# A change to a kernel

A Trainium2 kernel in raw Bass. Each change is traced through the code before it is run; then its result is given, and at the end why.

## The inputs

From the reference program:

~~~python
D_MODEL = 1024
BATCH = 1
SEQ = 256
DEPTH = 2
GROUP_WIDTH = D_MODEL // 4
HEAD_DIM = 64
N_FOX_HEADS = GROUP_WIDTH // HEAD_DIM
N_DIL_HEADS = GROUP_WIDTH // HEAD_DIM
N_DIFF_HEADS = GROUP_WIDTH // HEAD_DIM
DIFF_HALF = HEAD_DIM // 2
S5_CH = 16
S5_GROUPS = GROUP_WIDTH // S5_CH
S5_STATE = 64
BLOCK = 128
DIL_PAIRS = ((128, 1), (512, 4), (2048, 16))
REL_BUCKETS = 32
REL_MAX_EXACT = REL_BUCKETS // 2
REL_MAX_DIST = 2048
N_KEYS = 128
N_EXPERTS = N_KEYS * N_KEYS
PEER_HEADS = 8
PEER_TOPK = 16
PEER_QDIM = 256
PEER_CHUNK = 128
RMS_EPS = 1e-6
SPLIT_SIZES = [GROUP_WIDTH, GROUP_WIDTH, GROUP_WIDTH, N_FOX_HEADS,
               GROUP_WIDTH, GROUP_WIDTH, GROUP_WIDTH,
               GROUP_WIDTH, GROUP_WIDTH, GROUP_WIDTH,
               GROUP_WIDTH]
SPLIT_POINTS = [int(v) for v in np.cumsum(SPLIT_SIZES)[:-1]]
IN_WIDTH = int(sum(SPLIT_SIZES))
kernel_name = "hybrid_fox_dilated_diff_s5_peer"
~~~

The reference program's inputs, by name, type and shape:

~~~text
x: float32 [1, 256, 1024]
w_in: float32 [2, 1024, 2564]
b_forget: float32 [2, 4]
w_out: float32 [2, 1024, 1024]
norm_mix: float32 [2, 1024]
norm_ffn: float32 [2, 1024]
fox_q_norm: float32 [2, 64]
fox_k_norm: float32 [2, 64]
dil_q_norm: float32 [2, 64]
dil_k_norm: float32 [2, 64]
diff_q_norm: float32 [2, 32]
diff_k_norm: float32 [2, 32]
diff_lambda: float32 [2, 4, 32]
diff_out_norm: float32 [2, 64]
rel_bias: float32 [32, 8]
s5_a_re: float32 [2, 16, 64]
s5_a_im: float32 [2, 16, 64]
s5_log_dt: float32 [2, 16]
s5_b_re: float32 [2, 16, 64, 16]
s5_b_im: float32 [2, 16, 64, 16]
s5_c_re: float32 [2, 16, 16, 64]
s5_c_im: float32 [2, 16, 16, 64]
s5_d: float32 [2, 16, 16]
s5_glu_w: float32 [2, 256, 256]
s5_glu_b: float32 [2, 256]
peer_wq: float32 [2, 1024, 2048]
peer_keys: float32 [2, 8, 2, 128, 128]
peer_u: float32 [2, 16384, 1024]
peer_v: float32 [2, 16384, 1024]
~~~

## The kernel

This version passes the check below. Parts that the changes do not touch are left out, as marked.

~~~python
import math
from contextlib import ExitStack
import numpy as np
import concourse.bass as bass
from concourse import mybir
ALU = mybir.AluOpType
ACT = mybir.ActivationFunctionType
AX = mybir.AxisListType.X
F32 = mybir.dt.float32
U32 = mybir.dt.uint32
P = 128
D = 1024
SEQ = 256
NB = SEQ // P
DEPTH = 2
KC = D // P
GW = D // 4
HD = 64
NH = GW // HD
DH = HD // 2
S5_G, S5_C, S5_N = 16, 16, 64
NJ = S5_G * S5_N // P
BUCKETS, MAX_EXACT, MAX_DIST = 32, 16, 2048
NK = 128
NE = NK * NK
PH, TOPK = 8, 16
HP = 2 * PH
SLOTS = PH * TOPK
EPS = 1e-6
NEG = -1.0e30
RING_G = 4
RING = 2 * RING_G
# ... lines 33 to 45 stand in the diff
KEY_GROUPS = (2, 0, 1)
KEYS_DONE = (5, 8, 11)
OUT_CUTS = (0, 3, 6, KC)
# ... lines 49 to 51 left out
R_BF = 384
R_LAM = 388
# ... lines 54 to 56 left out
R_W = 1032
# ... lines 58 to 61 left out
C_GAIN = 662
# ... lines 63 to 66 left out
S_CI = S_CR + GW
S_W = S_CI + GW
# ... lines 69 to 81 left out
        self.eng, self.sem, self.n = eng, sem, 0
# ... lines 83 to 86 left out
    def free(self, ins):
        ins.then_inc(self.sem, 1)
        self.n += 1
    def join(self):
        self.eng.wait_ge(self.sem, self.n)
def plan_steps():
    project = [[f"project {k}", f"project {k + 1}"] for k in range(0, KC, 2)]
    start = [["rows 0", "square 0"], ["mean 0"] + project[0], project[1], project[2], ["row"] + project[3] + ["z"]]
    middle = [["s5 in", "lam", "qk sums"],
              ["bu", "qk scale 0"],
              ["keys 0", "turn back 0"],
              ["logits 0", "softmax 0", "turn back 1"],
              ["logits 2", "differ 0", "scan 0"],
              ["weights 0", "keys 1", "softmax 1", "scan 1"],
# ... lines 101 to 119 left out
    def do(names, n):
        for name in names:
            word = name.rsplit(" ", 1)
            if word[-1].isdigit():
# ... lines 124 to 132 stand in the diff
             ["project 0", "project 1", "project 2", "pairs 1", "ids 1"],
             ["project 3", "project 4", "project 5", "pairs 2", "ids 2"],
             ["row", "project 6", "project 7", "pairs 3", "ids 3", "z"]]
# ... lines 136 to 158 left out
def trunk(nc, x_in, w_in, w_out, row_in, gain_ffn, s5_in, glu_w, peer_wq, keys_t, table_u, table_v,
          rel_bias, const_in, bucket_in, out):
    ctx = ExitStack()
    with ctx:
        def sb(name, shape, dt=F32):
            return ctx.enter_context(nc.sbuf_tensor(name, shape, dt))
        def sem(name):
            return ctx.enter_context(nc.semaphore(name))
        ring_u = sb("ring_u", [P, RING, D])
        ring_v = sb("ring_v", [P, RING, D])
        W = sb("W", [P, 16384])
        x = sb("x", [P, NB, D])
        h = sb("h", [P, NB, D])
        hT = sb("hT", [P, KC, P])
        zq = sb("zq", [P, ZQ_W])
        zkv = sb("zkv", [P, NB, KV_W])
        bias = sb("bias", [P, 2 * NH, SEQ])
        cst = sb("cst", [P, C_W])
        row = sb("row", [P, R_W])
        s5t = sb("s5t", [P, 3072])
        glu = sb("glu", [P, 2, GW])
        small = sb("small", [P, 768])
        mags = sb("mags", [P, DEPTH, NJ])
        ids = sb("ids", [P, NB, SLOTS], U32)
# ... lines 183 to 185 left out
        weights = sb("weights", [P, RING])
        diag = sb("diag", [P, RING, P])
        junk = sb("junk", [P, D], mybir.dt.bfloat16)
        win = W[:, WIN_AT:WIN_AT + WIN_SLOTS * IN_W].rearrange("p (k n) -> p k n", n=IN_W)
        wout_v = W[:, 8192:16384].rearrange("p (k n) -> p k n", k=KC)
        wq_slots = [W[:, 8192 + 4096 * i:12288 + 4096 * i].rearrange("p (k n) -> p k n", k=KC) for i in range(2)]
# ... lines 192 to 197 stand in the diff
        ones, causal = cst[:, C_ONE:C_ONE + P], cst[:, C_MASK:C_MASK + P]
        hm2, hm4 = cst[:, C_HM2:C_HM2 + 2], cst[:, C_HM4:C_HM4 + 4]
        mixed = h
        def by(ap, n):
            return ap.rearrange("p (n k) -> p n k", k=n)
        cosT, sinT = by(s5t[:, 0:1024], P), by(s5t[:, 1024:2048], P)
        bT = by(s5t[:, 2048:2560], P)
        cR, cI = s5t[:, 2560:2816], s5t[:, 2816:3072]
        pbuf = by(T[:, 0:1024], SEQ)
        um = by(T[:, 0:1024], P)
        pT = by(T[:, 1024:2048], P)
        qm = T[:, 2048:3072]
        kT = T[:, 3072:3584].rearrange("p (i k) -> p i k", k=SEQ)
        ybuf, sbuf, gT = T[:, 3584:3840], T[:, 3840:4096], T[:, 1024:1280]
        s5a, s5b, s5c, s5d = [by(T[:, 4096 + 1024 * i:5120 + 1024 * i], P) for i in range(4)]
        sq = T[:, 4096:5632]
        gain_f = T[0:1, 7168:8192]
        co_sq, skip = T[:, 7168:7424], T[:, 7424:7680]
        v16, i16f, best = by(T[:, 0:256], TOPK), by(T[:, 256:512], TOPK), by(T[:, 512:640], TOPK)
        posf, idf = T[:, 640:768], [T[:, 768:896], T[:, 896:1024]]
        i16, pos = by(T[:, 1024:1280].bitcast(U32), TOPK), by(T[:, 1280:1408].bitcast(U32), TOPK)
        posd = T[:, 1408:1536].bitcast(U32)
        cand = by(T[:, 1536:2048], 2 * P)
        hit = T[:, 2048:2560].rearrange("p (n k a) -> p n k a", k=TOPK, a=TOPK)
        kts, qts, sc2 = by(T[:, 2560:4608], NK), by(T[:, 4608:6656], P), by(T[:, 6656:7168], NK)
        mix_rstd, ffn_rstd = small[:, 8:9], [small[:, 408 + b:409 + b] for b in range(NB)]
        def gain_cols(n, i):
            c0 = C_GAIN + (2 * (n // NB) + i) * KC
# ... lines 226 to 232 stand in the diff
        s5_in_done = [sem(f"s5_in_{n}") for n in range(DEPTH)]
        lines_ps, lines_copied = sem("lines_ps"), sem("lines_copied")
        s5_tabled, s5_out, out_stored = sem("s5_tabled"), sem("s5_out"), sem("out_stored")
        u_in = [sem(f"u_in{i}") for i in range(RING)]
        v_in = [sem(f"v_in{i}") for i in range(RING)]
        dots_done, gelu_done, weights_done, diag_ready, v_used = (
            sem("dots_done"), sem("gelu_done"), sem("weights_done"), sem("diag_ready"), sem("v_used"))
# ... lines 240 to 245 stand in the diff
            sem("keys_load"))
        sumsq, mean_inv, rstd, h_ready = sem("sumsq"), sem("mean_inv"), sem("rstd"), sem("h_ready")
        rows_ps, rows_dve, rows_act = sem("rows_ps"), sem("rows_dve"), sem("rows_act")
        chunk_used, z_ps, z_dve, z_act = sem("chunk_used"), sem("z_ps"), sem("z_dve"), sem("z_act")
        s5_exp, s5_ang, s5_sin, s5_bx, s5_bt_ps = sem("s5_exp"), sem("s5_ang"), sem("s5_sin"), sem("s5_bx"), sem("s5_bt_ps")
        lam_sum, lam_exp = sem("lam_sum"), sem("lam_exp")
        qk_inv, qk_rstd, qk_ready = sem("qk_inv"), sem("qk_rstd"), sem("qk_ready")
        f_bias, f_ln, f_ready = sem("f_bias"), sem("f_ln"), sem("f_ready")
        keys_ps, keys_ready = sem("keys_ps"), sem("keys_ready")
        logit_ps, logit_max, p_exp, p_ready = sem("logit_ps"), sem("logit_max"), sem("p_exp"), sem("p_ready")
        pT_ps, pT_ready, o_ps, o_used = sem("pT_ps"), sem("pT_ready"), sem("o_ps"), sem("o_used")
        co_inv, co_rstd, co_ready = sem("co_inv"), sem("co_rstd"), sem("co_ready")
        uT_ps, um_ready, bu_ps, bu_used = sem("uT_ps"), sem("um_ready"), sem("bu_ps"), sem("bu_used")
        s5_state, y_ps, y_ready, g_ready = sem("s5_state"), sem("y_ps"), sem("y_ready"), sem("g_ready")
        gT_ps, gT_ready, glu_ps, glu_sum, glu_sig, mixed_ready = (
            sem("gT_ps"), sem("gT_ready"), sem("glu_ps"), sem("glu_sum"), sem("glu_sig"), sem("mixed_ready"))
        gain_ps, mT_ps, mT_dve, mT_act, wo_ps, x_ready = sem("gain_ps"), sem("mT_ps"), sem("mT_dve"), sem("mT_act"), sem("wo_ps"), sem("x_ready")
        qT_ps, qT_ready, sc_ps, sc_used = sem("qT_ps"), sem("qT_ready"), sem("sc_ps"), sem("sc_used")
        best_sub, gate_exp, ids_ready, gates_ready = sem("best_sub"), sem("gate_exp"), sem("ids_ready"), sem("gates_ready")
        K_BANK, Q_BANK = (2, 6, 6), (3, 5, 7)
        def o_at(g):
            return ps[:, 3, 0:256] if g == 1 else ps[:, 7, 256:512]
        plan = plan_steps()
        def walk(steps):
# ... lines 270 to 289 stand in the diff
            for n in range(PASSES):
                layer, b = n // NB, n % NB
# ... lines 292 to 340 stand in the diff
                        continue
                    if n and i >= 2:
# ... lines 343 to 348 stand in the diff
            sp.wait_ge(out_stored, 16 * NB)
        @block.scalar
        def _(a):
            step = Order(a, act_step)
            def phases(_, n):
                a.wait_ge(s5_in_done[n], 16)
                a.activation(small[:, 16:24], s5p[n][:, S_DT:S_DT + NJ], ACT.Exp).then_inc(s5_exp, 1)
                a.wait_ge(s5_ang, 2 * n + 1)
                a.activation(mags[:, n, :], small[:, 24:32], ACT.Exp).then_inc(s5_exp, 1)
            def lines_out(n, i):
                a.wait_ge(lines_ps, 1)
                a.activation(line_sb, ps[0:2 * NH, 0, :], ACT.Copy).then_inc(lines_copied, 1)
# ... lines 361 to 368 stand in the diff
                    if n >= NB:
                        a.wait_ge(x_done, n - NB + 1)
                    elif n == 0:
                        a.wait_ge(x_load, 16)
                else:
                    a.wait_ge(x_ready, n + 1)
                if m:
                    a.wait_ge(sumsq, m)
                    a.wait_ge(mean_inv, m)
                a.activation(junk[:, :], x[:, b, :], ACT.Square, accum_out=small[:, 0:1]).then_inc(sumsq, 1)
            def mean(n, i):
                m = 2 * n + i
                a.wait_ge(mean_inv, m + 1)
                a.activation((mix_rstd, ffn_rstd[n % NB])[i], small[:, 4:5], ACT.Sqrt).then_inc(rstd, 1)
            def rows(n, i):
# ... lines 384 to 386 left out
                for k in range(4, KC):
                    a.activation(hT[:, k, :], ps[:, 3 + 2 * i, (k - 4) * P:(k - 3) * P], ACT.Copy,
                                 scale=gain_cols(n, i)[:, k:k + 1]).then_inc(rows_act, 1)
            def layer_row(n, i):
                if n % NB == 0:
                    a.wait_ge(lam_sum, n // NB + 1)
                    a.activation(small[:, 42:44], small[:, 40:42], ACT.Exp).then_inc(lam_exp, 1)
# ... lines 394 to 403 stand in the diff
                    a.wait_ge(ids_ready, 4 * n)
                u2 = T[:, 0:1024].rearrange("p (h j t) -> p h j t", h=2, j=4)
                for j in range(4):
                    a.activation(u2[:, :, j, :], by(ps[:, 2, 0:256], P), ACT.Copy, scale=hm4[:, j:j + 1]).then_inc(um_ready, 1)
            def keys(n, g):
# ... lines 409 to 415 left out
                for j in range(c):
                    a.activation(q4[:, :, j, :], tq, ACT.Copy, scale=hm[:, j:j + 1]).then_inc(keys_ready, 1)
# ... lines 418 to 429 stand in the diff
                a.wait_ge(logit_max, 4 * n + g + 1)
                if 4 * n + g:
# ... lines 432 to 473 left out
            def take_dots(n, i):
# ... lines 475 to 480 left out
                a.activation(acts[:, g * RING_G:(g + 1) * RING_G], dots[:, g * RING_G:(g + 1) * RING_G],
                             ACT.Gelu_apprx_tanh, scale=ffn_rstd[n % NB]).then_inc(gelu_done, 1)
            def weigh(n, i):
# ... lines 484 to 487 left out
                for s in range(g * RING_G, (g + 1) * RING_G):
                    a.activation(diag[:, s, :], ident, ACT.Copy, scale=weights[:, s:s + 1]).then_inc(diag_ready, 1)
            walk({"phases": phases, "lines": lines_out, "tables": tables, "square": square, "mean": mean, "rows": rows,
                  "row": layer_row, "z": z_out, "s5 in": s5_inputs, "keys": keys, "qk sums": qk_sums, "softmax": softmax,
                  "weights": head_weights, "co sums": co_sums, "s5 out": s5_output, "gate rows": gate_rows, "glu": glu_out,
                  "mixed rows": mixed_rows, "query": query, "ids": find_ids, "dots": take_dots, "weigh": weigh})
        @block.vector
# ... lines 495 to 501 stand in the diff
                for part in (PI_A, PI_B, PI_C):
# ... lines 503 to 516 stand in the diff
                at = tables_at[n]
                cosT, sinT, cR, cI = by(at[:, 0:1024], P), by(at[:, 1024:2048], P), at[:, 2560:2816], at[:, 2816:3072]
                v.wait_ge(s5_sin, 2 * n + 2)
                step(v.tensor_tensor(cosT, cosT, cosT, ALU.mult))
# ... lines 521 to 548 left out
                step(v.tensor_tensor(b2, b0, b1, ALU.add))
                step(v.tensor_scalar(bx[:, 1, :, 0, :], b2, hm2[:, 0:1], None, ALU.mult))
                v.tensor_scalar(bx[:, 1, :, 1, :], b2, hm2[:, 1:2], None, ALU.mult).then_inc(s5_bx, 1)
                step(v.tensor_copy(cR, s5p[n][:, S_CR:S_CR + GW]))
# ... lines 553 to 559 stand in the diff
                if m:
                    v.wait_ge(rstd, m)
                step(v.tensor_scalar(small[:, 4:5], small[:, 0:1], 1.0 / D, EPS, ALU.mult, ALU.add))
                v.reciprocal(small[:, 4:5], small[:, 4:5]).then_inc(mean_inv, 1)
            def rows(n, i):
                v.wait_ge(rows_ps, 2 * n + i + 1)
                v.tensor_tensor(hT[:, 0:4, :], by(ps[:, 2 + 2 * i, :], P), bc(gain_cols(n, i)[:, 0:4], 2, P), ALU.mult)\
                    .then_inc(rows_dve, 1)
            def gain(n, i):
# ... lines 569 to 573 left out
            def layer_row(n, i):
# ... lines 575 to 577 left out
                lam = row[:, R_LAM:R_LAM + 128].rearrange("p (a b d) -> p a b d", a=2, b=2)
                prod = small[:, 224:288].rearrange("p (a d) -> p a d", a=2)
                step(v.tensor_tensor(prod, lam[:, :, 0, :], lam[:, :, 1, :], ALU.mult))
                v.reduce_sum(small[:, 40:42], prod, AX).then_inc(lam_sum, 1)
# ... lines 582 to 585 left out
            def lam_out(n, i):
# ... lines 587 to 589 left out
                step(v.tensor_tensor(nlam, small[:, 43:44], small[:, 42:43], ALU.subtract))
                step(v.tensor_tensor(nlam, nlam, row[:, R_LC:R_LC + 1], ALU.subtract))
            nlam = small[:, 44:45]
# ... lines 593 to 630 stand in the diff
                    for a_, src in enumerate((zq[:, GW * g:GW * (g + 1)], zkv[:, b, KEYS + GW * g:KEYS + GW * (g + 1)])):
                        zz = by(src, w)
                        r = rs[:, a_, NH * g:NH * g + heads]
# ... lines 634 to 637 left out
                    for zz, gg in pair:
                        v.tensor_tensor(zz, zz, bc(gg, 1, heads), ALU.mult).then_inc(qk_ready, 1)
# ... lines 640 to 832 left out
        def _(pe):
            pe.wait_ge(cst_in, 16)
            pe.wait_ge(x_load, 16)
            def rows(n, i):
# ... lines 837 to 839 left out
                    pe.wait_ge(mT_act, 2 * n + 2)
                elif n:
                    pe.wait_ge(sc_used, 4 * n - 2)
                    pe.wait_ge(h_ready, n)
                    if n >= NB:
                        pe.wait_ge(x_done, n - NB + 1)
                for k in range(KC):
                    mm = pe.transpose(ps[:, 2 + 2 * i + k // 4, (k % 4) * P:(k % 4 + 1) * P], x[:, b, k * P:(k + 1) * P], ident)
                mm.then_inc(rows_ps, 1)
                if i:
                    pe.wait_ge(ffn_load, 16 * (n + 1))
                    for c in range(2):
                        mm = pe.matmul(ps[:, 2 + c, :], ones[0:1, :], gain_f[:, c * 512:(c + 1) * 512], start=True, stop=True)
# ... lines 853 to 874 stand in the diff
                    if k == KC - 1:
                        mm.then_inc(z_ps, 1)
# ... lines 877 to 884 stand in the diff
            def bu(n, i):
                pe.wait_ge(um_ready, 4 * n + 4)
                if n < NB:
                    pe.wait_ge(s5_tabled, 1)
                else:
                    pe.wait_ge(s5_load, 16 * (n // NB))
                for hf in range(2):
                    for r in range(2):
                        for j in range(4):
                            mm = pe.matmul(ps[:, 4 + 2 * hf + r, j * P:(j + 1) * P], bT[:, 2 * r + hf, :], um[:, 4 * hf + j, :],
                                           start=True, stop=True)
                mm.then_inc(bu_ps, 1)
            def keys(n, k):
# ... lines 898 to 906 left out
                for i in range(2):
                    for s in range(b + 1):
                        c0 = KEYS + GW * g + i * P
# ... lines 910 to 1005 left out
            def mixed_rows(n, i):
# ... lines 1007 to 1013 left out
                for k in range(6 * i, 6 + 2 * i):
                    mm = pe.transpose(ps[:, 4 + k // 4, (k % 4) * P:(k % 4 + 1) * P], mixed[:, n % NB, k * P:(k + 1) * P], ident)
                mm.then_inc(mT_ps, 1)
            def out_rows(n, i):
                if i == 0:
                    pe.wait_ge(mT_dve, n + 1)
                    pe.wait_ge(wout_load, 16 * (n + 1))
                    pe.wait_ge(p_exp, 16 * n + 16)
                pe.wait_ge(mT_act, 2 * n + 1 + i // 2)
                for k in range(OUT_CUTS[i], OUT_CUTS[i + 1]):
                    for c in range(2):
                        mm = pe.matmul(ps[:, 2 + c, :], hT[:, k, :], wout_v[:, k, c * 512:(c + 1) * 512], start=(k == 0), stop=(k == KC - 1))
                if i == 2:
                    mm.then_inc(wo_ps, 1)
            def query(n, q):
                if q == 0:
                    pe.wait_ge(rows_dve, 2 * n + 2)
                    pe.wait_ge(rows_act, 4 * (2 * n + 2))
                elif q >= 2:
                    pe.wait_ge(qT_ready, 4 * n + q - 1)
                pe.wait_ge(wq_in[q % 2], 16 * (2 * n + q // 2 + 1))
                for i in range(4):
                    for k in range(KC):
                        mm = pe.matmul(ps[:, 6 + q % 2, i * P:(i + 1) * P], wq_at(n, q)[:, k, i * P:(i + 1) * P], hT[:, k, :],
                                       start=(k == 0), stop=(k == KC - 1))
                mm.then_inc(qT_ps, 1)
            def score(n, q):
# ... lines 1041 to 1043 left out
                pe.wait_ge(qT_ready, 4 * n + q + 1)
                for i in range(4):
                    mm = pe.matmul(ps[:, 2 + q, i * NK:(i + 1) * NK], qts[:, 4 * q + i, :], kts[:, 4 * q + i, :], start=True, stop=True)
                mm.then_inc(sc_ps, 1)
            def add_rows(n, i):
                m, g = HALVES * n + i, i % 2
                if i == 0:
                    if n:
                        pe.wait_ge(x_done, n)
                    else:
                        pe.wait_ge(s5_tabled, DEPTH)
                for j in range(RING_G):
                    s, k = g * RING_G + j, RING_G * i + j
                    pe.wait_ge(v_in[s], 16 * (m // 2 + 1))
                    pe.wait_ge(diag_ready, RING_G * m + j + 1)
                    for c in range(2):
# ... lines 1060 to 1066 stand in the diff
        def _(gp):
            gp.wait_ge(toep_out, 16)
            gp.wait_ge(s5_out, 16 * (DEPTH - 1))
# ... lines 1070 to 1123 left out
        lam = 0.8 - 0.6 * math.exp(-0.3 * n)
        c[n] = lam, 1.0 - lam, n * NE, 0.0
    return c
def kernel(x, w_in, b_forget, w_out, norm_mix, norm_ffn, fox_q_norm, fox_k_norm, dil_q_norm, dil_k_norm,
# ... lines 1128 to 1131 left out
    L = DEPTH
    rows = np.concatenate([np.asarray(t).reshape(L, -1) for t in (
        fox_q_norm, fox_k_norm, dil_q_norm, dil_k_norm, diff_q_norm, diff_k_norm, diff_out_norm, b_forget,
        diff_lambda, layer_constants(), s5_d, s5_glu_b)], axis=1)
# ... lines 1136 to 1147 left out
    w_in = np.concatenate([parts[i] for i in IN_ORDER], axis=2)
    dt = np.repeat(np.asarray(s5_log_dt)[:, :, None], S5_N, axis=2)
    s5 = np.concatenate([by_state(s5_a_re), by_state(s5_a_im), by_state(dt), by_state(s5_b_re), by_state(s5_b_im),
                         c_blocks(s5_c_re), c_blocks(s5_c_im)], axis=2)
    keys = np.asarray(peer_keys).reshape(L, HP, NK, P).transpose(0, 3, 1, 2)
# ... lines 1153 to 1165 left out
~~~

## The check

Each version is built for the chip and then run in the instruction-level simulator with its race detector on. The run must end, and the outputs must be finite and agree with the reference within bounds. A version can fail by a data race, a semaphore race, a deadlock, NaN or inf, wrong values, a read of memory that it has not written, or a refusal by the build. The simulator fills memory that was never written with NaN and refuses most reads of bytes that still belong to an earlier tile.

## Change 1, to the kernel above

~~~diff
--- before.py
+++ after.py
@@ -33,13 +33,15 @@
 PASSES = DEPTH * NB
 HALVES = SLOTS // RING_G
 IN_SPLIT = [GW, GW, GW, NH, GW, GW, GW, GW, GW, GW, GW]
-IN_ORDER = [0, 4, 7, 10, 3, 1, 5, 8, 2, 6, 9]
+IN_ORDER = [7, 10, 8, 9, 1, 2, 0, 3, 5, 6, 4]
 IN_W = sum(IN_SPLIT)
 SU, FF = 3 * GW, 4 * GW
 ZQ_W = FF + NH
 KV_W = IN_W - ZQ_W
 KEYS, VALS = 0, 3 * GW
-BANK_CUTS = [0, 512, 1024, 1412, 1796, 2180, IN_W]
+BANK_CUTS = [0, 512, 1024, 1536, 1796, 2308, IN_W]
+FIRST_CUTS = (0, 1024, 1796, IN_W)
+TOEP_W = 384
 WIN_SLOTS = 5
 WIN_AT = 2560
 GROUPS = (2, 2, 0, 1)
@@ -124,9 +126,19 @@
                 plan.append((word[0], n, int(word[1])))
             else:
                 plan.append((name, n, 0))
-    first = [["lines"], ["rows 0", "square 0", "phases 0", "tables 0", "phases 1", "mean 0", "tables 1"]] + project + \
-        [["row", "z", "turned 0", "turned 1"]] + middle + \
-        [["score 0", "best 0", "pairs 0", "query 1", "score 1", "ids 0", "query 2", "score 2", "query 3", "score 3"]]
+    first = [["lines", "rows 0", "square 0", "mean 0", "phases 0", "tables 0"],
+             ["columns 0", "columns 1", "columns 2", "columns 3", "z 0", "row"],
+             ["columns 4", "s5 in", "lam", "qk sums 1", "columns 5", "turned 0", "bu", "qk scale 2"],
+             ["keys 0", "turn back 0", "columns 6", "logits 0", "softmax 0", "turn back 1"],
+             ["columns 7", "z 1", "logits 2", "differ 0", "scan 0"],
+             ["weights 0", "columns 8", "softmax 1", "scan 1", "qk sums 2"],
+             ["heads 0", "columns 9", "differ 1", "qk scale 3", "turn on 0"],
+             ["weights 1", "keys 1", "columns 10", "logits 4", "columns 11", "logits 5", "softmax 2", "z 2", "qk sums 3", "turn on 1"],
+             ["weights 2", "heads 1", "inverse 2", "qk scale 1"],
+             ["keys 2", "heads 2", "logits 6", "co sums"]] + middle[10:14] + \
+        [["out 0", "gated", "phases 1"], ["mixed rows 1", "out 1", "out 2", "rows 1", "square 1", "gain"],
+         ["query 0", "tables 1", "turned 1", "mean 1"],
+         ["score 0", "best 0", "pairs 0", "query 1", "score 1", "ids 0", "query 2", "score 2", "query 3", "score 3"]]
     for names in first:
         do(names, 0)
     inner = [["best 1"], ["rows 0", "square 0", "best 2"], ["mean 0", "best 3"],
@@ -192,6 +204,9 @@
         wq_early = [ring_u[:, 4 * i:4 * i + 4, :].rearrange("p a d -> p (a d)").rearrange("p (k n) -> p k n", k=KC) for i in range(2)]
         def wq_at(n, i):
             return wq_early[i] if n == 0 and i < 2 else wq_slots[i % 2]
+        first_at = [t.rearrange("p (k n) -> p k n", k=KC) for t in (
+            W[:, 8192:16384], ring_u[:, :, :].rearrange("p a d -> p (a d)")[:, 0:KC * (FIRST_CUTS[2] - FIRST_CUTS[1])],
+            ring_v[:, :, :].rearrange("p a d -> p (a d)")[:, 0:KC * (FIRST_CUTS[3] - FIRST_CUTS[2])])]
         T = W[:, 0:8192]
         ident, tri = cst[:, C_ID:C_ID + P], cst[:, C_TRI:C_TRI + P]
         triones = cst[:, C_TRI:C_TRI + 2 * P]
@@ -226,7 +241,7 @@
             return cst[:, c0:c0 + KC]
         ps = ctx.enter_context(nc.psum_tensor("ps", [P, 8, 512], F32))
         lines = nc.dram_tensor("lines", [2 * NH, 512], F32, kind="Internal").ap()
-        toep = nc.dram_tensor("toep", [2 * NH, P, 512], F32, kind="Internal").ap()
+        toep = nc.dram_tensor("toep", [2 * NH, P, TOEP_W], F32, kind="Internal").ap()
         s5_dram = nc.dram_tensor("s5_dram", [DEPTH - 1, P, 3072], F32, kind="Internal").ap()
         cst_in, x_load, line_in = sem("cst_in"), sem("x_load"), sem("line_in")
         bias_in, lines_out, toep_out = sem("bias_in"), sem("lines_out"), sem("toep_out")
@@ -240,6 +255,7 @@
         x_done = sem("x_done")
         dve_step, act_step = sem("dve_step"), sem("act_step")
         win_in = [sem(f"win_in{k}") for k in range(WIN_SLOTS)]
+        first_in = [sem(f"first_in{k}") for k in range(KC)]
         wq_in = [sem(f"wq_in{k}") for k in range(2)]
         row_load, s5_load, glu_load, ffn_load, wout_load, keys_load = (
             sem("row_load"), sem("s5_load"), sem("glu_load"), sem("ffn_load"), sem("wout_load"),
@@ -270,20 +286,53 @@
             for name, n, i in plan:
                 if name in steps:
                     steps[name](n, i)
-        line = ring_u[0:BUCKETS + 2, 0, 0:512]
-        tab = ring_u[0:BUCKETS + 2, 2, 0:2 * NH]
-        line_sb = ring_u[0:2 * NH, 3, 0:512]
-        s5p = [ring_v[:, 0, 0:S_W], ring_v[:, 7, 0:S_W]]
-        ang, turns = by(ring_v[:, 1, :], P), by(ring_v[:, 2, :], P)
-        bsc = [ring_v[:, 3, :], h[:, 1, :]]
-        tables_at = [s5t[:, :], ring_v[:, 4:7, :].rearrange("p a n -> p (a n)")]
+        line = ring_u[0:BUCKETS + 2, 7, 0:512]
+        line_sb = ring_u[0:2 * NH, 7, 512:1024]
+        tab = ring_u[0:BUCKETS + 2, 6, 512:512 + 2 * NH]
+        s5p = [T[:, 7168:7168 + S_W], ring_v[:, 7, 0:S_W]]
+        angs = [by(T[:, 1024:2048], P), by(ring_v[:, 0, :], P)]
+        turn_counts = [by(T[:, 2048:3072], P), by(ring_v[:, 1, :], P)]
+        bsc = [T[:, 6144:7168], ring_v[:, 2, :]]
+        tables_at = [s5t[:, :], ring_v[:, 3:6, :].rearrange("p a n -> p (a n)")]
+        def z_bank(n, bank):
+            return (2, 3, 0, 1, 0, 1)[bank] if n == 0 else 2 + bank
+        def z_counts(n, group):
+            return (3 * n + 3, 4 * n + 4) if group is None else (3 * n + (1, 3, 3)[group], 4 * n + (1, 2, 4)[group])
+        QK_HEADS = ((0, 16), (8, 16), (0, 4), (4, 8))
+        def qk_count(n, i):
+            return n + 3 if i == 0 else i
         block = ctx.enter_context(nc.Block())
         @block.sync
         def _(sp):
+            x_rows = x_in.rearrange("(b p) d -> p b d", p=P)
             sp.dma_start(line, bucket_in).then_inc(line_in, 16)
             sp.dma_start(tab, rel_bias).then_inc(line_in, 16)
+            sp.dma_start(x[:, 0, :], x_rows[:, 0, :]).then_inc(x_load, 16)
             sp.dma_start(cst[:, :], const_in).then_inc(cst_in, 16)
-            sp.dma_start(x[:, :, :], x_in.rearrange("(b p) d -> p b d", p=P)).then_inc(x_load, 16)
+            sp.dma_start(s5p[0], s5_in[0]).then_inc(s5_in_done[0], 16)
+            def load_columns(group, rows, k):
+                c0, c1 = FIRST_CUTS[group:group + 2]
+                src = w_in[0, :, c0:c1].rearrange("(k p) n -> p k n", p=P)
+                sp.dma_start(first_at[group][:, rows, :], src[:, rows, :]).then_inc(first_in[k], 16)
+            for k in range(4):
+                load_columns(0, slice(2 * k, 2 * k + 2), k)
+            sp.dma_start(row[:, :], row_in[0].partition_broadcast(P)).then_inc(row_load, 16)
+            sp.wait_ge(lines_copied, 1)
+            sp.dma_start(lines, line_sb).then_inc(lines_out, 16)
+            sp.wait_ge(lines_out, 16)
+            spread = bass.AP(lines.tensor, 0, [[512, 2 * NH], [0, P], [1, TOEP_W]])
+            sp.dma_start(toep, spread).then_inc(toep_out, 16)
+            for k in range(2):
+                load_columns(1, slice(4 * k, 4 * k + 4), 4 + k)
+            sp.wait_ge(toep_out, 16)
+            for i in range(2 * NH):
+                skew = bass.AP(toep.tensor, i * P * TOEP_W + P - 1, [[TOEP_W - 1, P], [1, SEQ]])
+                sp.dma_start(bias[:, i, :], skew).then_inc(bias_in, 16)
+            for k in range(2):
+                load_columns(2, slice(4 * k, 4 * k + 4), 6 + k)
+            sp.dma_start(s5p[1], s5_in[1]).then_inc(s5_in_done[1], 16)
+            sp.dma_start(glu[:, :, :], glu_w[0].rearrange("(k p) n -> p k n", p=P)).then_inc(glu_load, 16)
+            sp.dma_start(x[:, 1, :], x_rows[:, 1, :]).then_inc(x_load, 16)
             def load_chunk(n, k):
                 slot = (k + 2) % WIN_SLOTS
                 sp.dma_start(win[:, slot, :], w_in[n // NB, k * P:(k + 1) * P, :]).then_inc(win_in[slot], 16)
@@ -292,49 +341,32 @@
                 if n:
                     sp.wait_ge(qT_ps, 4 * n)
                     sp.wait_ge(h_ready, n)
-                for k in range(3):
-                    load_chunk(n, k)
-                    if n == 0 and k < DEPTH:
-                        sp.dma_start(s5p[k], s5_in[k]).then_inc(s5_in_done[k], 16)
-                if n:
+                    for k in range(3):
+                        load_chunk(n, k)
                     sp.wait_ge(sc_used, 4 * n)
-                for k in range(3, WIN_SLOTS):
-                    load_chunk(n, k)
-                if b == 0:
-                    if layer:
+                    for k in range(3, WIN_SLOTS):
+                        load_chunk(n, k)
+                    if b == 0:
                         sp.wait_ge(mixed_ready, n)
-                    sp.dma_start(row[:, :], row_in[layer].partition_broadcast(P)).then_inc(row_load, 16)
-                    if layer:
+                        sp.dma_start(row[:, :], row_in[layer].partition_broadcast(P)).then_inc(row_load, 16)
                         sp.wait_ge(s5_out, 16 * layer)
                         sp.wait_ge(y_ps, n)
                         sp.dma_start(s5t[:, :], s5_dram[layer - 1]).then_inc(s5_load, 16)
-                    sp.dma_start(glu[:, :, :], glu_w[layer].rearrange("(k p) n -> p k n", p=P)).then_inc(glu_load, 16)
+                        sp.dma_start(glu[:, :, :], glu_w[layer].rearrange("(k p) n -> p k n", p=P)).then_inc(glu_load, 16)
+                    for k in range(WIN_SLOTS, KC):
+                        sp.wait_ge(chunk_used, (KC - 1) * (n - 1) + k - WIN_SLOTS + 1)
+                        load_chunk(n, k)
+                sp.wait_ge(z_ps, 6 * n + 6 if n else 2)
+                sp.dma_start(wout_v, w_out[layer].rearrange("(k p) n -> p k n", p=P)).then_inc(wout_load, 16)
                 if n == 0:
-                    sp.wait_ge(lines_copied, 1)
-                    sp.dma_start(lines, line_sb).then_inc(lines_out, 16)
-                    sp.wait_ge(lines_out, 16)
-                    spread = bass.AP(lines.tensor, 0, [[512, 2 * NH], [0, P], [1, 512]])
-                    sp.dma_start(toep, spread).then_inc(toep_out, 16)
-                for k in range(WIN_SLOTS, KC):
-                    sp.wait_ge(chunk_used, (KC - 1) * n + k - WIN_SLOTS + 1)
-                    load_chunk(n, k)
-                if n == 0:
-                    sp.wait_ge(toep_out, 16)
-                    for i in range(2 * NH):
-                        skew = bass.AP(toep.tensor, i * P * 512 + P - 1, [[511, P], [1, SEQ]])
-                        sp.dma_start(bias[:, i, :], skew).then_inc(bias_in, 16)
+                    sp.wait_ge(z_ps, 4)
                     for i in range(2):
                         sp.dma_start(wq_at(n, i), peer_wq[layer, :, i * 512:(i + 1) * 512].rearrange("(k p) n -> p k n", p=P))\
                             .then_inc(wq_in[i], 16)
-                sp.wait_ge(z_ps, 6 * n + 6)
-                sp.dma_start(wout_v, w_out[layer].rearrange("(k p) n -> p k n", p=P)).then_inc(wout_load, 16)
                 sp.wait_ge(y_ready, n + 1)
                 sp.dma_start(gain_f, gain_ffn[layer:layer + 1, :]).then_inc(ffn_load, 16)
                 sp.wait_ge(mixed_ready, n + 1)
                 sp.dma_start(kts, keys_t[layer]).then_inc(keys_load, 16)
-                if n == 0:
-                    sp.wait_ge(s5_tabled, 2)
-                    sp.dma_start(s5_dram[0], tables_at[1]).then_inc(s5_out, 16)
                 sp.wait_ge(wo_ps, n + 1)
                 for i in range(4):
                     if n == 0 and i < 2:
@@ -343,6 +375,9 @@
                         sp.wait_ge(qT_ps, 4 * n + i - 1)
                     sp.dma_start(wq_at(n, i), peer_wq[layer, :, i * 512:(i + 1) * 512].rearrange("(k p) n -> p k n", p=P))\
                         .then_inc(wq_in[i % 2], 16)
+                if n == 0:
+                    sp.wait_ge(s5_tabled, 2)
+                    sp.dma_start(s5_dram[0], tables_at[1]).then_inc(s5_out, 16)
             for b in range(NB):
                 sp.wait_ge(x_done, PASSES - NB + b + 1)
                 sp.dma_start(out[b * P:(b + 1) * P, :], x[:, b, :]).then_inc(out_stored, 16)
@@ -361,8 +396,8 @@
             def tables(_, n):
                 sinT, cosT = by(tables_at[n][:, 1024:2048], P), by(tables_at[n][:, 0:1024], P)
                 a.wait_ge(s5_ang, 2 * n + 2)
-                a.activation(sinT, ang, ACT.Sin).then_inc(s5_sin, 1)
-                a.activation(cosT, ang, ACT.Sin, scale=0.5).then_inc(s5_sin, 1)
+                a.activation(sinT, angs[n], ACT.Sin).then_inc(s5_sin, 1)
+                a.activation(cosT, angs[n], ACT.Sin, scale=0.5).then_inc(s5_sin, 1)
             def square(n, i):
                 m, b = 2 * n + i, n % NB
                 if i == 0:
@@ -394,10 +429,13 @@
             def z_out(n, i):
                 b = n % NB
                 a.wait_ge(rstd, 2 * n + 1)
-                for bank, dst in ((1, zq[:, 512:1024]), (3, zkv[:, b, 384:768]), (4, zkv[:, b, 768:1152]), (5, zkv[:, b, 1152:1536])):
+                kv = zkv[:, b, :].rearrange("p (s k) -> p s k", s=2)
+                for bank, dst in ((1, kv[:, :, 512:768]), (2, kv[:, :, 0:256]), (4, kv[:, :, 256:512]), (5, zq[:, 256:512])):
+                    if n == 0 and bank // 2 != i:
+                        continue
                     a.wait_ge(z_ps, 6 * n + bank + 1)
-                    c0, c1 = BANK_CUTS[bank:bank + 2]
-                    a.activation(dst, ps[:, 2 + bank, 0:c1 - c0], ACT.Copy, scale=mix_rstd).then_inc(z_act, 1)
+                    src = ps[:, z_bank(n, bank), 0:BANK_CUTS[bank + 1] - BANK_CUTS[bank]]
+                    a.activation(dst, src if bank == 5 else by(src, 256), ACT.Copy, scale=mix_rstd).then_inc(z_act, 1)
             def s5_inputs(n, i):
                 a.wait_ge(uT_ps, n + 1)
                 if n:
@@ -418,12 +456,15 @@
                 a.activation(kT[:, :, 0:nk], ps[:, K_BANK[g], 0:2 * nk].rearrange("p (i k) -> p i k", k=nk), ACT.Copy)\
                     .then_inc(keys_ready, 1)
             def qk_sums(n, i):
-                a.wait_ge(f_bias, n + 1)
-                step(a.activation(small[:, 56:60], small[:, 48:52], ACT.Abs))
-                step(a.activation(small[:, 56:60], small[:, 56:60], ACT.Exp, scale=-1.0))
-                a.activation(small[:, 64:68], small[:, 56:60], ACT.Ln, bias=1.0).then_inc(f_ln, 1)
-                a.wait_ge(qk_inv, n + 1)
-                a.activation(small[:, 128:160], small[:, 96:128], ACT.Sqrt).then_inc(qk_rstd, 1)
+                if i in (0, 2):
+                    a.wait_ge(f_bias, n + 1)
+                    step(a.activation(small[:, 56:60], small[:, 48:52], ACT.Abs))
+                    step(a.activation(small[:, 56:60], small[:, 56:60], ACT.Exp, scale=-1.0))
+                    a.activation(small[:, 64:68], small[:, 56:60], ACT.Ln, bias=1.0).then_inc(f_ln, 1)
+                a.wait_ge(qk_inv, qk_count(n, i))
+                h0, h1 = QK_HEADS[i]
+                inv, rs = [small[:, c:c + 32].rearrange("p (a n) -> p a n", a=2)[:, :, h0:h1] for c in (96, 128)]
+                a.activation(rs, inv, ACT.Sqrt).then_inc(qk_rstd, 1)
             def softmax(n, g):
                 nk = P * (n % NB + 1)
                 lg = ps[:, 2:4, :].rearrange("p c n -> p (c n)")
@@ -495,7 +536,6 @@
         def _(v):
             step = Order(v, dve_step)
             v.wait_ge(cst_in, 16)
-            v.wait_ge(x_load, 16)
             def reduce_angle(t, k):
                 step(v.tensor_scalar(k, t, 1.0 / TWO_PI, ROUND, ALU.mult, ALU.add))
                 step(v.tensor_scalar(k, k, ROUND, None, ALU.subtract))
@@ -503,14 +543,14 @@
                     step(v.scalar_tensor_tensor(out=t, in0=k, scalar=-part, in1=t, op0=ALU.mult, op1=ALU.add))
             def phases(_, n):
                 ar, ai = s5p[n][:, S_AR:S_AR + NJ], s5p[n][:, S_AI:S_AI + NJ]
-                th, kk = small[:, 208:216], small[:, 216:224]
+                th, kk, ang = small[:, 208:216], small[:, 216:224], angs[n]
                 v.wait_ge(s5_in_done[n], 16)
                 v.wait_ge(s5_exp, 2 * n + 1)
                 v.tensor_tensor(small[:, 24:32], small[:, 16:24], ar, ALU.mult).then_inc(s5_ang, 1)
                 step(v.tensor_tensor(th, small[:, 16:24], ai, ALU.mult))
                 reduce_angle(th, kk)
                 step(v.tensor_tensor(ang, bc(th, 2, P), bc(cst[:, C_TAU:C_TAU + P], 1, NJ), ALU.mult))
-                reduce_angle(ang, turns)
+                reduce_angle(ang, turn_counts[n])
                 v.tensor_scalar(ang, ang, 3.1415925, -3.1415925, ALU.min, ALU.max).then_inc(s5_ang, 1)
             def tables(_, n):
                 ar, ai, mag = s5p[n][:, S_AR:S_AR + NJ], s5p[n][:, S_AI:S_AI + NJ], mags[:, n, :]
@@ -553,7 +593,7 @@
                 step(v.tensor_scalar(cI, s5p[n][:, S_CI:S_CI + GW], -1.0, None, ALU.mult))
             def turned(_, n):
                 v.wait_ge(s5_bt_ps, n + 1)
-                v.tensor_copy(tables_at[n][:, 2048:2560], ps[:, 1 - n, :]).then_inc(s5_tabled, 1)
+                v.tensor_copy(tables_at[n][:, 2048:2560], ps[:, 4 - 4 * n, :]).then_inc(s5_tabled, 1)
             def mean(n, i):
                 m = 2 * n + i
                 v.wait_ge(sumsq, m + 1)
@@ -593,38 +633,45 @@
             def z_out(n, i):
                 b = n % NB
                 v.wait_ge(rstd, 2 * n + 1)
-                v.wait_ge(z_ps, 6 * n + 1)
-                v.tensor_scalar(zq[:, 0:512], ps[:, 2, :], mix_rstd, None, ALU.mult).then_inc(z_dve, 1)
-                v.wait_ge(z_ps, 6 * n + 3)
-                v.tensor_scalar(zq[:, FF:ZQ_W], ps[:, 4, 0:NH], mix_rstd, None, ALU.mult).then_inc(z_dve, 1)
-                v.tensor_scalar(zkv[:, b, 0:384], ps[:, 4, NH:388], mix_rstd, None, ALU.mult).then_inc(z_dve, 1)
+                for bank, c0, c1, dst in ((0, 0, 512, zq[:, 512:1024]), (3, 0, GW, zq[:, 0:GW]), (3, GW, GW + NH, zq[:, FF:ZQ_W])):
+                    if n == 0 and bank // 2 != i:
+                        continue
+                    v.wait_ge(z_ps, 6 * n + bank + 1)
+                    v.tensor_scalar(dst, ps[:, z_bank(n, bank), c0:c1], mix_rstd, None, ALU.mult).then_inc(z_dve, 1)
             def qk_sums(n, i):
                 b = n % NB
                 f = small[:, 48:52]
-                v.wait_ge(z_dve, 3 * n + 3)
-                v.wait_ge(z_act, 4 * n + 4)
-                v.tensor_tensor(f, zq[:, FF:FF + NH], row[:, R_BF:R_BF + NH], ALU.add).then_inc(f_bias, 1)
-                step(v.tensor_tensor(sq[:, 0:768], zq[:, 0:768], zq[:, 0:768], ALU.mult))
-                step(v.tensor_tensor(sq[:, 768:1536], zkv[:, b, KEYS:KEYS + 768], zkv[:, b, KEYS:KEYS + 768], ALU.mult))
+                done = z_counts(n, (None, 0, 1, 2)[i])
+                v.wait_ge(z_dve, done[0])
+                v.wait_ge(z_act, done[1])
+                if i in (0, 2):
+                    v.tensor_tensor(f, zq[:, FF:FF + NH], row[:, R_BF:R_BF + NH], ALU.add).then_inc(f_bias, 1)
+                c0, c1 = ((0, 768), (512, 768), (0, 256), (256, 512))[i]
+                step.free(v.tensor_tensor(sq[:, c0:c1], zq[:, c0:c1], zq[:, c0:c1], ALU.mult))
+                step(v.tensor_tensor(sq[:, 768 + c0:768 + c1], zkv[:, b, KEYS + c0:KEYS + c1], zkv[:, b, KEYS + c0:KEYS + c1], ALU.mult))
                 s2 = sq.rearrange("p (a n) -> p a n", a=2)
                 st = small[:, 96:128].rearrange("p (a n) -> p a n", a=2)
-                step(v.reduce_sum(st[:, :, 0:8], s2[:, :, 0:512].rearrange("p a (n d) -> p a n d", d=HD), AX))
-                step(v.reduce_sum(st[:, :, 8:16], s2[:, :, 512:768].rearrange("p a (n d) -> p a n d", d=DH), AX))
-                step(v.tensor_scalar(st[:, :, 0:8], st[:, :, 0:8], 1.0 / HD, EPS, ALU.mult, ALU.add))
-                step(v.tensor_scalar(st[:, :, 8:16], st[:, :, 8:16], 1.0 / DH, EPS, ALU.mult, ALU.add))
-                v.reciprocal(small[:, 96:128], small[:, 96:128]).then_inc(qk_inv, 1)
+                h0, h1 = QK_HEADS[i]
+                if h0 < 8:
+                    k1 = min(h1, 8)
+                    step(v.reduce_sum(st[:, :, h0:k1], s2[:, :, HD * h0:HD * k1].rearrange("p a (n d) -> p a n d", d=HD), AX))
+                    step(v.tensor_scalar(st[:, :, h0:k1], st[:, :, h0:k1], 1.0 / HD, EPS, ALU.mult, ALU.add))
+                if h1 > 8:
+                    step(v.reduce_sum(st[:, :, 8:16], s2[:, :, 512:768].rearrange("p a (n d) -> p a n d", d=DH), AX))
+                    step(v.tensor_scalar(st[:, :, 8:16], st[:, :, 8:16], 1.0 / DH, EPS, ALU.mult, ALU.add))
+                v.reciprocal(st[:, :, h0:h1], st[:, :, h0:h1]).then_inc(qk_inv, 1)
             def qk_scale(n, i):
                 b, f = n % NB, small[:, 48:52]
-                if i == 0:
+                if i in (0, 3):
                     v.wait_ge(f_ln, n + 1)
                     ls, nls = small[:, 352 + NH * b:356 + NH * b], small[:, 360 + NH * b:364 + NH * b]
                     step(v.tensor_scalar(nls, f, 0.0, None, ALU.min))
                     step(v.tensor_tensor(ls, nls, small[:, 64:68], ALU.subtract))
                     v.tensor_scalar(nls, ls, -1.0, None, ALU.mult).then_inc(f_ready, 1)
-                    v.wait_ge(qk_rstd, n + 1)
+                v.wait_ge(qk_rstd, n + 3 if n else (0, 3, 1, 2)[i])
                 width, gains = (HD, HD, DH), (R_FQ, R_DQ, R_CQ)
                 rs = small[:, 128:160].rearrange("p (a n) -> p a n", a=2)
-                for k, g in (((0, 2), (1, 0)), ((2, 1),))[i]:
+                for k, g in (((0, 2), (1, 0)), ((2, 1),), ((0, 2),), ((1, 0),))[i]:
                     w, r0 = width[g], gains[g]
                     heads = GW // w
                     pair = []
@@ -853,22 +900,44 @@
                     mm.then_inc(gain_ps, 1)
             def turned(_, n):
                 pe.wait_ge(s5_bx, n + 1)
-                pe.wait_ge(lines_copied, 1)
+                if n:
+                    pe.wait_ge(z_act, 4)
                 for k in range(4):
-                    mm = pe.transpose(ps[:, 1 - n, k * P:(k + 1) * P], bsc[n][:, 512 + k * P:512 + (k + 1) * P], ident)
+                    mm = pe.transpose(ps[:, 4 - 4 * n, k * P:(k + 1) * P], bsc[n][:, 512 + k * P:512 + (k + 1) * P], ident)
                 mm.then_inc(s5_bt_ps, 1)
             def lines_out(n, i):
                 pe.wait_ge(line_in, 32)
                 pe.matmul(ps[0:2 * NH, 0, :], tab, line, start=True, stop=True).then_inc(lines_ps, 1)
+            def first_columns(n, i):
+                group, part = i // 4, i % 4
+                if i == 0:
+                    pe.wait_ge(rows_dve, 1)
+                    pe.wait_ge(rows_act, 4)
+                elif i == 4:
+                    pe.wait_ge(lines_copied, 1)
+                elif i == 8:
+                    pe.wait_ge(z_dve, 3)
+                    pe.wait_ge(z_act, 2)
+                if group == 0:
+                    pe.wait_ge(first_in[part], 16)
+                elif part % 2 == 0:
+                    pe.wait_ge(first_in[2 + 2 * group + part // 2], 16)
+                for k in range(2 * part, 2 * part + 2):
+                    for bank in range(2 * group, 2 * group + 2):
+                        c0, c1 = BANK_CUTS[bank:bank + 2]
+                        a0 = c0 - FIRST_CUTS[group]
+                        mm = pe.matmul(ps[:, z_bank(0, bank), 0:c1 - c0], hT[:, k, :], first_at[group][:, k, a0:a0 + c1 - c0],
+                                       start=(k == 0), stop=(k == KC - 1))
+                        if k == KC - 1:
+                            mm.then_inc(z_ps, 1)
             def project(n, k):
                 if k == 0:
                     pe.wait_ge(rows_dve, 2 * n + 1)
                     pe.wait_ge(rows_act, 4 * (2 * n + 1))
-                    if n:
-                        pe.wait_ge(qT_ready, 4 * n)
-                        pe.wait_ge(sc_used, 4 * n)
+                    pe.wait_ge(qT_ready, 4 * n)
+                    pe.wait_ge(sc_used, 4 * n)
                 slot = (k + 2) % WIN_SLOTS
-                pe.wait_ge(win_in[slot], 16 * (n * (1 + (slot >= 2)) + k // WIN_SLOTS + 1))
+                pe.wait_ge(win_in[slot], 16 * ((n - 1) * (1 + (slot >= 2)) + k // WIN_SLOTS + 1))
                 for i in range(6):
                     c0, c1 = BANK_CUTS[i:i + 2]
                     mm = pe.matmul(ps[:, 2 + i, 0:c1 - c0], hT[:, k, :], win[:, slot, c0:c1], start=(k == 0), stop=(k == KC - 1))
@@ -877,8 +946,8 @@
                 if k < KC - 1:
                     mm.then_inc(chunk_used, 1)
             def s5_inputs(n, i):
-                pe.wait_ge(z_act, 4 * n + 4)
-                pe.wait_ge(z_dve, 3 * n + 3)
+                pe.wait_ge(z_act, 4 * n + 4 if n else 1)
+                pe.wait_ge(z_dve, 3 * n + 3 if n else 1)
                 for j in range(2):
                     mm = pe.transpose(ps[:, 2, j * P:(j + 1) * P], zq[:, SU + j * P:SU + (j + 1) * P], ident)
                 mm.then_inc(uT_ps, 1)
@@ -1060,7 +1129,8 @@
                         mm = pe.matmul(ps[:, c, :], diag[:, s, :], ring_v[:, s, c * 512:(c + 1) * 512], start=(k == 0),
                                        stop=(k == SLOTS - 1), skip_group_check=True)
                     mm.then_inc(v_used, 1)
-            walk({"lines": lines_out, "turned": turned, "rows": rows, "project": project, "s5 in": s5_inputs, "bu": bu, "keys": keys,
+            walk({"lines": lines_out, "turned": turned, "rows": rows, "project": project,
+                  "columns": first_columns, "s5 in": s5_inputs, "bu": bu, "keys": keys,
                   "logits": logits, "weights": head_weights, "heads": heads, "y": s5_y, "gate rows": gate_rows, "glu": glu_out,
                   "mixed rows": mixed_rows, "out": out_rows, "query": query, "score": score, "rows of v": add_rows})
         @block.gpsimd
~~~

### Trace

1. Hunks in order.
- Constants: `IN_ORDER`, `BANK_CUTS` reordered; new `FIRST_CUTS`, `TOEP_W`.
- Plan: pass 0 uses "columns", split "z", "qk sums 1..3", "qk scale 2, 3"; "phases 1", "tables 1", "turned 1" move late.
- `first_at` views over `W[:, 8192:]`, `ring_u`, `ring_v`; `toep` width 384; semaphores `first_in`.
- Early buffers (`line`, `tab`, `s5p`, `angs`, `bsc`, `tables_at`) move; helpers `z_bank`, `z_counts`, `QK_HEADS`, `qk_count`.
- SP: `x` loaded in two DMAs, pass 0 weights through `load_columns`, other loads reordered, `s5_out` store later.
- ACT: `angs[n]`, split `z_out`, split `qk_sums`.
- DVE: `v.wait_ge(x_load, 16)` removed; phases, `turned`, z, qk parts changed.
- PE: `turned` bank and wait, `first_columns`, `project` counts, `s5_inputs` waits.

2. Column order. Widths give bank 0 = parts 7, 10 (0 to 512); bank 1 = 8, 9; bank 2 = 1, 2; bank 3 = 0, 3 (260); bank 4 = 5, 6; bank 5 = 4, with IN_W 2564. Destinations: bank 0 to `zq[:, 512:1024]`, so part 10 sits at SU = 768. Bank 3 to `zq[:, 0:GW]` and FF. Bank 5 to `zq[:, 256:512]`. Banks 1, 2, 4 put a key at 512, 0, 256 and its value 768 further on. Everything lands in place, and each bank holds at most 512 fp32, one PSUM bank.

3. Weight space. Group 0 is 8*1024 = 8192 columns in `W[:, 8192:16384]`. Group 1 is 8*772 = 6176, so it ends at `ring_u` row 6, column 31; `tab` begins at row 6, column 512, and `line`, `line_sb` are in row 7. Group 2 is 8*768 = 6144, rows 0 to 5 of `ring_v`; `s5p[1]` is row 7. No overlap while loading.

4. `ring_v` reuse: `angs[1]`, `turn_counts[1]`, `bsc[1]` and `tables_at[1]` take rows 0 to 5. Could DVE write them while the columns are still read? "phases 1" follows "qk sums 3" on DVE, which waits `z_act` 4; ACT reached 4 after `z_ps` 6, the end of columns 11. Closed.

5. Overwrites by later weight loads. `wout_v` waits `z_ps` 2, and both increments come at k = 7 of group 0. Early `wq` waits `z_ps` 4, the end of group 1; it also covers `line`, read before `lines_ps`, and `line_sb`, whose store is waited through `lines_out`. Sound.

6. PSUM in pass 0. Group 0 uses banks 2, 3 after `rows_dve` 1 and `rows_act` 4. Group 1 uses banks 0, 1 after `lines_copied`. Group 2 reuses 0, 1 after `z_dve` 3, `z_act` 2: DVE counts 1 at z 0 and 3 at z 1, ACT 1 and 2. `turned 1` writes bank 0 after `z_act` 4. `s5_inputs` writes bank 2 after `z_dve` 1, the read of that bank. `turned 0` writes bank 4, and `bu` waits `s5_tabled` 1 first. Ordered.

7. `first_in` counts: group 0 part p waits index p; columns 4 and 6 wait 4 and 5; columns 8 and 10 wait 6 and 7. One DMA per semaphore, each covering the rows read.

8. `project` for n = 1: slot 2 gets k = 0 and 5, waits 16 and 32; slot 0 gets k = 3, waits 16. For n = 2 slot 2 waits 48. `chunk_used` for n = 1, k = 5 waits 1. The counts agree.

9. qk counts. Pass 0 raises `qk_inv` to 1, 2, 3 and `qk_rstd` likewise; scale 2, 3, 1 wait 1, 2, 3. Pass 1 waits 4 on both. `f_bias` rises once per pass. No stall here.

10. `toep`: the last skew element is at 127 + 127*383 + 255 = 127*384 + 255, and the largest in-row column is 127 + 255 = 382, below 384. In bounds.

11. `sq` and the scan. "qk sums 2" writes T columns 4096 to 4352 and 4864 to 5120, inside `s5a`, after "scan 1". Is `s5a` live then? The bodies of the scan and "turn on" are left out; this stays open.

12. The split of `x`. SP first issues `sp.dma_start(x[:, 0, :], ...)` with `x_load` += 16, and much later `sp.dma_start(x[:, 1, :], x_rows[:, 1, :]).then_inc(x_load, 16)`. Can the second fill the waits for 16? PE waits `x_load` 16 before `lines_ps`; ACT raises `lines_copied` after that, and SP waits `lines_copied` before the second DMA. So the first increments are all in by then, and a wait for 16 means block 0.

13. Who orders block 1? In pass n = 1, b = 1, ACT `square` has
`if n >= NB: a.wait_ge(x_done, n - NB + 1)` and `elif n == 0: a.wait_ge(x_load, 16)`.
For n = 1 with NB = 2 neither runs. It waits `sumsq` 2 and `mean_inv` 2, raised by pass 0 work, then reads `x[:, 1, :]`. PE `rows(1, 0)` waits `sc_used` 2 and `h_ready` 1, skips `x_done`, and transposes `x[:, b, ...]`. Its opening wait is still `pe.wait_ge(x_load, 16)`, which block 0 alone meets.

14. Can an unseen line wait for 32? The earlier version raised `x_load` by 16 only, in one DMA, so a wait for 32 in an unchanged line would have hung that passing version. The diff adds no `x_load` wait and removes DVE's. Hence nothing waits for 32.

15. Is there an indirect order? SP issues later DMAs such as `wout_v` and `kts` whose semaphores are waited. The Trainium skill's page on DMA bandwidth and descriptors says completion is not FIFO per issuing engine, and that only the full 16 of a DMA's increment means all its data landed. SP itself never waits for this DMA either. So the write of `x[:, 1, :]` and the ACT and PE reads of pass 1 are unordered, on every schedule, even if the bytes usually arrive long before.

16. Progress up to that point: SP stops first at `lines_copied`, whose producers need `line_in`, `cst_in` and `x_load` 16, all issued earlier. The x, row, s5 and first weight loads precede their users' needs. No cycle appears in the printed waits.

17. Weighing. The missing wait on block 1 is certain from the printed lines and is a DMA write against engine reads. The `sq` overlap is only possible and would show as wrong values at the end. NaN from late bytes is unlikely given the distance in time. The race detector should report the unordered access to `x[:, 1, :]` first.

Verdict before the run: it fails with a data race (chance of passing: 5 in 100).

### Result

The version failed with a semaphore race.

~~~text
SemaphoreRace: PE (I-5962) waits for semaphore $150 wq_in0 >= 16, which can be met by SP (I-85) (incremented it to 16) and also by SP (I-92) (incremented it to 32): on hardware the wait may pass after either.
~~~

## Trying a fix

PE's `query(0, 0)` waits `wq_in[0] >= 16`. SP I-85 is the early load into `wq_early[0]` (to 16), I-92 the `i = 2` load (to 32). For n = 0 the `if n and i >= 2` wait is skipped, so I-92 follows only `wo_ps` 1, which orders it neither after PE's wait nor after I-85's increments. The change moved the `wout_v` load ahead of the early loads; before, its awaited completion likely ordered them. The `i = 3` load on `wq_in[1]` skips the same wait on SP. SP must see each early load complete before adding to its semaphore; waiting on that semaphore is enough, without waiting for a query. Steps 13 to 15 also show block 1 of `x` without its own wait, so ACT and PE get one for 32.

~~~diff
--- before.py
+++ after.py
@@ -372,5 +372,7 @@
                     if n == 0 and i < 2:
                         continue
-                    if n and i >= 2:
+                    if n == 0:
+                        sp.wait_ge(wq_in[i % 2], 16)
+                    elif i >= 2:
                         sp.wait_ge(qT_ps, 4 * n + i - 1)
                     sp.dma_start(wq_at(n, i), peer_wq[layer, :, i * 512:(i + 1) * 512].rearrange("(k p) n -> p k n", p=P))\
@@ -404,6 +406,6 @@
                     if n >= NB:
                         a.wait_ge(x_done, n - NB + 1)
-                    elif n == 0:
-                        a.wait_ge(x_load, 16)
+                    else:
+                        a.wait_ge(x_load, 16 * n + 16)
                 else:
                     a.wait_ge(x_ready, n + 1)
@@ -891,4 +893,6 @@
                     if n >= NB:
                         pe.wait_ge(x_done, n - NB + 1)
+                    else:
+                        pe.wait_ge(x_load, 32)
                 for k in range(KC):
                     mm = pe.transpose(ps[:, 2 + 2 * i + k // 4, (k % 4) * P:(k % 4 + 1) * P], x[:, b, k * P:(k + 1) * P], ident)
~~~

Each second increment of `wq_in[0]` and `wq_in[1]` now follows the full first 16, so a wait for 16 has one meaning. The early loads depend on nothing after `z_ps` 4, so SP cannot stall there. The count of 32 on `x_load` equals its two DMAs, both issued before pass 1. The remaining risk is a second hidden fault, chiefly the reuse of `sq` inside `s5a` or a count in a left-out line. Chance of passing: 77 in 100.

The patched version gave wrong values.

~~~text
output 0 (1, 256, 1024): relative error 4.812e+00 (under 2e-2 is asked for); farthest at (0, 78, 217): 53.70287322998047 for 2.111891508102417
~~~

### A second try, on top of the first

The semaphore race is gone and the run reaches its end, so the first cause held; a value fault that it hid now shows, with row 78 of block 0 far off. Step 11 left the likely place open. In pass 0, `qk sums 2` stands after `scan 1` and before both `turn on` steps, and writes T columns 4096 to 4352 and 4864 to 5120, parts of both halves of `s5a`. `qk sums 3` stands after `turn on 0` and writes 4352 to 4608 and 5120 to 5376, in `s5a` and `s5b`. Before the change all squares preceded the scan. All these writers are on DVE, and its `step` waits stand between them, so no race need be reported. The split sums need scratch outside the S5 buffers; row 6 of `ring_v` is taken by neither weights nor tables. That S5 values are live there rests on left-out bodies.

~~~diff
--- before.py
+++ after.py
@@ -650,15 +650,17 @@
                     v.tensor_tensor(f, zq[:, FF:FF + NH], row[:, R_BF:R_BF + NH], ALU.add).then_inc(f_bias, 1)
                 c0, c1 = ((0, 768), (512, 768), (0, 256), (256, 512))[i]
-                step.free(v.tensor_tensor(sq[:, c0:c1], zq[:, c0:c1], zq[:, c0:c1], ALU.mult))
-                step(v.tensor_tensor(sq[:, 768 + c0:768 + c1], zkv[:, b, KEYS + c0:KEYS + c1], zkv[:, b, KEYS + c0:KEYS + c1], ALU.mult))
-                s2 = sq.rearrange("p (a n) -> p a n", a=2)
+                sw = c1 - c0
+                squares = ring_v[:, 6, 0:512] if i else sq
+                step.free(v.tensor_tensor(squares[:, 0:sw], zq[:, c0:c1], zq[:, c0:c1], ALU.mult))
+                step(v.tensor_tensor(squares[:, sw:2 * sw], zkv[:, b, KEYS + c0:KEYS + c1], zkv[:, b, KEYS + c0:KEYS + c1], ALU.mult))
+                s2 = squares.rearrange("p (a n) -> p a n", a=2)
                 st = small[:, 96:128].rearrange("p (a n) -> p a n", a=2)
                 h0, h1 = QK_HEADS[i]
                 if h0 < 8:
                     k1 = min(h1, 8)
-                    step(v.reduce_sum(st[:, :, h0:k1], s2[:, :, HD * h0:HD * k1].rearrange("p a (n d) -> p a n d", d=HD), AX))
+                    step(v.reduce_sum(st[:, :, h0:k1], s2[:, :, HD * h0 - c0:HD * k1 - c0].rearrange("p a (n d) -> p a n d", d=HD), AX))
                     step(v.tensor_scalar(st[:, :, h0:k1], st[:, :, h0:k1], 1.0 / HD, EPS, ALU.mult, ALU.add))
                 if h1 > 8:
-                    step(v.reduce_sum(st[:, :, 8:16], s2[:, :, 512:768].rearrange("p a (n d) -> p a n d", d=DH), AX))
+                    step(v.reduce_sum(st[:, :, 8:16], s2[:, :, 512 - c0:768 - c0].rearrange("p a (n d) -> p a n d", d=DH), AX))
                     step(v.tensor_scalar(st[:, :, 8:16], st[:, :, 8:16], 1.0 / DH, EPS, ALU.mult, ALU.add))
                 v.reciprocal(st[:, :, h0:h1], st[:, :, h0:h1]).then_inc(qk_inv, 1)
~~~

Each split sum now squares 256 query and 256 key columns into 512 columns of `ring_v` row 6. The weights end at row 5, `s5p[1]` is row 7, and GpSimd waits `s5_out` first, which follows these DVE steps. Offsets less `c0` give 0 to 256 for each part and the old ranges for part 0. The risk is that the wrong values come from a left-out line, such as scratch in `small` reused by the late tables. Chance of passing: 62 in 100.

The patched version passed the check.

The pass confirms both patches together. It does not isolate the `x_load` waits, and the patched version was not run on a chip. It cures both faults. Loads i = 2 and 3 of pass 0 give up overlap with their early loads; separate semaphores would also do. "Follows only `wo_ps` 1" is false: `sp.wait_ge(mixed_ready, n + 1)` precedes it too. That S5 values were live was a guess, which the pass supports.

## Why change 1 failed

The deciding rule for the race agrees with the Trainium skill's DMA page: two DMAs in flight must not share a semaphore on which a wait for the first can be filled in part by the second. The second increment is safe when it is ordered after that wait, or after the increments that the wait counted. Here it was ordered after neither. The passing kernel had the same pairs of loads. What protected them there was likely PE's wait on `wout_load` before `wo_ps`, since `wout_v` was then loaded after the early pair. By that page each engine's increment lands only after every earlier write of the same engine, and these loads, with 128 partitions outermost, each use all 16 engines. So the full `wout_load` count puts the early increments before it. That this was the cover in the checker is inferred, not printed. In the changed version `wout_v` goes first and proves nothing about the early loads, so a chip could read weights not yet landed (not run).

The second fault goes by another rule: scratch may be shared only while the other owner's values are dead. Here the `step` waits on DVE make the overwrite ordered, so the race detector accepts it and only the values show it. Before the change the order of the steps was itself the cover, since the one "qk sums" ran ahead of the S5 steps. The last patch changed nothing but where the split squares are kept, and the values then agreed.

The trace in hindsight. Step 5 went wrong. It checked the early `wq` loads only for what they overwrite and closed with "Sound"; no step counted `.then_inc(wq_in[i], 16)` against `.then_inc(wq_in[i % 2], 16)` and PE's wait for `16 * (2 * n + q // 2 + 1)`. Step 16 looked only for cycles.

Step 11 found the other fault's place and rightly left it open, though it named only the writes of "qk sums 2". Step 17 called it only possible, and expected wrong values from it, which is what the run gave once the race was gone.

Steps 13 and 14 rightly found that no wait on `x_load` covers `x[:, 1, :]`. Step 15 was wrong to call its load unordered on every schedule. That load is issued before `wout_v`, and both use all 16 engines. Each engine's increment of `wout_load` therefore lands after that engine's part of `x[:, 1, :]`. PE waits for `wout_load` before it raises `wo_ps`, and the pass 1 reads by PE and ACT come later. Step 17 took the missing cover as certain and so predicted the wrong failure. The added `x_load` waits make the order direct, but no run shows that they were needed.

To carry over. When a change reorders DMAs on one queue, list for each semaphore every pair of loads that raise it and of which some wait counts the first without the second, and find what orders the second increment after the full count of the first, or after the wait for it. A wait on a neighbouring load may be the only cover. It counts only while that load is issued after the first one and uses every engine that the first one uses, so moving it ahead removes the cover. When a change splits a step and moves its parts later, list also what each part writes to shared scratch and what is live there at its new place.
